# A change to a kernel

A Trainium2 kernel in Tile for eight cores. Each change is traced through the code before it is run; then its result is given, and at the end why.

## The inputs

From the reference program:

~~~python
D_MODEL = 2048
BATCH = 1
SEQ = 256
DEPTH = 2
RMS_EPS = 1e-5
HEAD_DIM = 64
SWA_Q_HEADS = (D_MODEL // 2) // HEAD_DIM
SWA_GQA_RATIO = 4
SWA_KV_HEADS = SWA_Q_HEADS // SWA_GQA_RATIO
SWA_GROUP = SWA_Q_HEADS // SWA_KV_HEADS
WINDOW = 128
BLOCK = 128
MLSTM_HEADS = 4
MLSTM_V_DIM = (D_MODEL // 2) // MLSTM_HEADS
MLSTM_QK_DIM = MLSTM_V_DIM // 2
MLSTM_CHUNK = 128
GATE_SOFTCAP = 15.0
FOX_HEAD_DIM = 128
FOX_HEADS = D_MODEL // FOX_HEAD_DIM
FOX_BLOCK = 128
FFN_HIDDEN = -(-(8 * D_MODEL) // (3 * 256)) * 256
EVEN_SIZES = (SWA_Q_HEADS * HEAD_DIM, SWA_KV_HEADS * HEAD_DIM, SWA_KV_HEADS * HEAD_DIM,
              MLSTM_HEADS * MLSTM_QK_DIM, MLSTM_HEADS * MLSTM_QK_DIM,
              MLSTM_HEADS * MLSTM_V_DIM, MLSTM_HEADS * MLSTM_V_DIM,
              MLSTM_HEADS, MLSTM_HEADS)
EVEN_IN = sum(EVEN_SIZES)
EVEN_MIX = SWA_Q_HEADS * HEAD_DIM + MLSTM_HEADS * MLSTM_V_DIM
FOX_IN = sum(FOX_SIZES)
FOX_MIX = FOX_HEADS * FOX_HEAD_DIM
def setup_float32(seed: int = 0) -> dict:
    key = jax.random.key(0)
    ks = jax.random.split(key, 18)
    f32 = jnp.float32
    n_even = (DEPTH + 1) // 2
    n_odd = DEPTH // 2
    nrm = lambda k, shape, s: s * jax.random.normal(k, shape, f32)
    return {
        'x': nrm(ks[0], (BATCH, SEQ, D_MODEL), 1.0),
        'norm_mix': 1.0 + nrm(ks[1], (DEPTH, D_MODEL), 0.02),
        'norm_ffn': 1.0 + nrm(ks[2], (DEPTH, D_MODEL), 0.02),
        'norm_final': 1.0 + nrm(ks[3], (D_MODEL,), 0.02),
        'w_in_even': nrm(ks[4], (n_even, D_MODEL, EVEN_IN), D_MODEL ** -0.5),
        'w_out_even': nrm(ks[5], (n_even, EVEN_MIX, D_MODEL), EVEN_MIX ** -0.5),
        'swa_sinks': nrm(ks[6], (n_even, SWA_Q_HEADS), 0.5),
        'mlstm_b_i': nrm(ks[7], (n_even, MLSTM_HEADS), 0.1),
        'mlstm_b_f': jax.random.uniform(ks[8], (n_even, MLSTM_HEADS), f32, 3.0, 6.0),
        'mlstm_head_gain': 1.0 + nrm(ks[9], (n_even, MLSTM_HEADS * MLSTM_V_DIM), 0.02),
        'w_in_odd': nrm(ks[10], (n_odd, D_MODEL, FOX_IN), D_MODEL ** -0.5),
        'fox_b_f': jax.random.uniform(ks[11], (n_odd, FOX_HEADS), f32, 1.0, 4.0),
        'w_out_odd': nrm(ks[12], (n_odd, FOX_MIX, D_MODEL), FOX_MIX ** -0.5),
        'w_gate': nrm(ks[13], (DEPTH, D_MODEL, FFN_HIDDEN), D_MODEL ** -0.5),
        'w_up': nrm(ks[14], (DEPTH, D_MODEL, FFN_HIDDEN), D_MODEL ** -0.5),
        'w_down': nrm(ks[15], (DEPTH, FFN_HIDDEN, D_MODEL), FFN_HIDDEN ** -0.5),
    }
def setup_float32(seed=0):
    import zlib
    import numpy as np
    out = dict(_drawn_inputs(seed))
    spreads = {}
    factors = {'norm_ffn': 2.854,
     'norm_final': 8.649,
     'swa_sinks': 2.866,
     'mlstm_b_i': 64.0,
     'mlstm_head_gain': 6.388}
    for name, (base, spread) in spreads.items():
        noise = np.random.default_rng([zlib.crc32(name.encode()), seed]).standard_normal(out[name].shape)
        drawn = base * np.exp(spread * noise) if base else spread * noise
        out[name] = __import__('jax').numpy.asarray(drawn.astype(out[name].dtype))
    for name, factor in factors.items():
        out[name] = (out[name] * factor).astype(out[name].dtype)
    return out
def setup_inputs():
    return {k: jnp.asarray(v).astype(jnp.bfloat16) for k, v in setup_float32(0).items()}
~~~

## The kernel

This version passes the check below.

~~~python
import numpy as np
import concourse.bass as bass
import concourse.tile as tile
from concourse import mybir
FP32 = mybir.dt.float32
BF = mybir.dt.bfloat16
ALU = mybir.AluOpType
ACTF = mybir.ActivationFunctionType
AX = mybir.AxisListType
GROUPS = [list(range(8))]
ALL = ("core_a", "core_b", "hbm")
D = 2048
P = 128
KT = 16
EPS = 1e-5
NEG = -1e30
def input_shard_spec():
    return {
        "swa_sinks": (None, ALL),
        "mlstm_head_gain": (None, ALL),
        "fox_b_f": (None, ALL),
        "w_out_odd": (None, ALL, None),
        "w_gate": (None, None, ALL),
        "w_up": (None, None, ALL),
        "w_down": (None, ALL, None),
    }
def _const_tables():
    i = np.arange(P)
    ident = np.eye(P, dtype=np.float32)
    tri_u = (i[:, None] <= i[None, :]).astype(np.float32)
    neg_tri_gt = -(i[:, None] > i[None, :]).astype(np.float32)
    q, k = i[:, None], i[None, :]
    mask_qk = np.where(k <= q, 0.0, NEG)
    mask_st = np.where(q <= k, 0.0, NEG)
    prev = np.where(k > q, -(q + P - k), NEG)
    own = np.where(k <= q, -(q - k), NEG)
    rest = np.concatenate([mask_qk, mask_st, prev, own, tri_u, neg_tri_gt], axis=1)
    row = np.zeros((8, 24), np.float32)
    om = np.zeros((8, P, 1), np.float32)
    for r in range(8):
        row[r, r // 2] = 1.0
        row[r, 8 + 4 + r // 2] = 1.0
        row[r, 16 + r % 2] = 1.0
        for j in range(2):
            row[r, 18 + j] = 2.0 ** (-8.0 * (2 * r + j + 1) / 16)
        om[r, 16 * r : 16 * r + 16] = 1.0
    return ident, rest.astype(np.float32), row, om.reshape(8 * P, 1)
class Kernel:
    def __init__(self, tc, ins, outs):
        self.tc, self.nc, self.ins, self.out = tc, tc.nc, ins, outs[0]
        self.dmas = []
    def after(self, ins, dep):
        self.tc.add_manual_dep(
            ins.ins,
            dep.ins.name,
            mybir.DependencyInfo(mybir.DependencyClass.Sync, mybir.DependencyReason.DATA),
            reason="bounded DMA queue",
        )
    def wdma(self, out, in_, gate=None, depth=3):
        ins = self.nc.sync.dma_start(out=out, in_=in_)
        if len(self.dmas) >= depth:
            self.after(ins, self.dmas[-depth])
        if gate is not None:
            self.after(ins, gate)
        self.dmas.append(ins)
        return ins
    def load_start(self):
        nc, ins, cp = self.nc, self.ins, self.cpool
        import ml_dtypes
        idn, rest, row, om = _const_tables()
        bf = lambda a: a.astype(ml_dtypes.bfloat16)
        t_id = nc.inline_tensor(bf(idn), name="ctab_ident")
        t_rest = nc.inline_tensor(bf(rest), name="ctab_rest")
        t_row = nc.inline_tensor(row, name="ctab_row")
        t_om = nc.inline_tensor(om, name="ctab_own")
        x = ins["x"]
        self.identt = cp.tile([P, P], BF, name="ident")
        self.ident = self.identt[:]
        self.xh = [self.xhp.tile([P, D], BF, name=f"xh{hf}") for hf in range(2)]
        nc.sync.dma_start(out=self.xh[0][:], in_=x[0, 0:P, :])
        nc.scalar.dma_start(out=self.ident, in_=t_id[:, :])
        w = ins["w_in_even"][0]
        self.win0 = self.winp.tile([P, KT, 904], BF, name="win", tag="win")
        wr = w.rearrange("(k p) c -> p k c", p=P)
        def ld(dst0, n, src):
            self.wdma(self.win0[:, :, dst0 : dst0 + n], wr[:, :, src], depth=4)
        self.pid = pid = nc.sync.partition_id()
        self.hid = hid = pid // 2
        ld(384, 8, slice(4608, 4616))
        nc.sync.dma_start(out=self.xh[1][:], in_=x[0, P : 2 * P, :])
        self.grow = cp.tile([32, 2, P], BF, name="grow")
        for j, nm in enumerate(("norm_mix", "norm_ffn")):
            nc.scalar.dma_start(out=self.grow[:, j, :], in_=ins[nm].rearrange("l (k p) -> (l k) p", p=P))
        self.cpc = cp.tile([P, 24], FP32, name="cpc")
        nc.sync.dma_start(out=self.cpc[:], in_=t_row[bass.ds(pid, 1), :].broadcast_to([P, 24]))
        ld(256, 128, bass.ds(hid * 128 + 1536, 128))
        self.cbf = cp.tile([P, 768], BF, name="cbf")
        nc.sync.dma_start(out=self.cbf[:], in_=t_rest[:, :])
        ld(392, 128, bass.ds(hid * 128 + 2048, 128))
        self.mask_qk = self.cbf[:, 0:128]
        self.mask_st = self.cbf[:, 128:256]
        self.dist = self.cbf[:, 256:512]
        ld(128, 64, bass.ds(hid * 64 + 1024, 64))
        ld(192, 64, bass.ds(hid * 64 + 1280, 64))
        ld(0, 128, bass.ds(pid * 128, 128))
        ld(520, 256, bass.ds(hid * 256 + 2560, 256))
        ld(776, 128, bass.ds(pid * 128 + 3584, 128))
        self.omask = cp.tile([P, 1], FP32, name="omask")
        nc.sync.dma_start(out=self.omask[:], in_=t_om[bass.ds(pid * P, P), :])
        g = nc.gpsimd
        self.wz = cp.tile([P, 512], BF, name="wz")
        g.memset(self.wz[:], 0.0)
        self.gb8 = cp.tile([P, 8], BF, name="gb8")
        g.dma_start(out=self.gb8[:, 0:4], in_=ins["mlstm_b_i"][0:1, :].broadcast_to([P, 4]))
        g.dma_start(out=self.gb8[:, 4:8], in_=ins["mlstm_b_f"][0:1, :].broadcast_to([P, 4]))
        self.sink = cp.tile([P, 2], BF, name="sink")
        g.dma_start(out=self.sink[:], in_=ins["swa_sinks"][0:1, :].broadcast_to([P, 2]))
        self.gain = cp.tile([P, 1], BF, name="gain")
        g.dma_start(out=self.gain[:], in_=ins["mlstm_head_gain"][0, :].rearrange("(p o) -> p o", o=1))
        self.foxb = cp.tile([P, 2], BF, name="foxb")
        g.dma_start(out=self.foxb[:], in_=ins["fox_b_f"][0:1, :].broadcast_to([P, 2]))
        self.gfin = cp.tile([16, D], BF, name="gfin")
        g.dma_start(out=self.gfin[:], in_=ins["norm_final"][0:D].rearrange("(o d) -> o d", o=1).broadcast_to([16, D]))
        g = nc.gpsimd
        self.va = [cp.tile([P, 257], BF, name=f"va{hf}") for hf in range(2)]
        for hf in range(2):
            g.memset(self.va[hf][:, 256:257], 1.0)
        self.mhalf = cp.tile([P, 1], FP32, name="mhalf")
        g.memset(self.mhalf[:], -0.5)
        self.qz, self.vz = [], []
        for hf in range(2):
            for lst, nm in ((self.qz, "qz"), (self.vz, "vz")):
                t = cp.tile([P, 384], BF, name=f"{nm}{hf}")
                g.memset(t[:], 0.0)
                lst.append(t)
        self.ones = cp.tile([P, P], FP32, name="ones")
        g.memset(self.ones[:], 1.0)
        self.nones = cp.tile([1, P], FP32, name="nones")
        g.memset(self.nones[:], -1.0)
        self.zrow = cp.tile([1, P], FP32, name="zrow")
        g.memset(self.zrow[:], 0.0)
        self.csh = cp.tile([P, 384], FP32, name="csh")
        self.tri_u = self.csh[:, 0:128]
        self.neg_tri_gt = self.csh[:, 128:256]
        self.i15 = self.csh[:, 256:384]
        self.gainf = cp.tile([P, 1], FP32, name="gainf")
        self.diag = cp.tile([P, P], BF, name="diag")
        self.wout, self.gu, self.dn = [None] * 2, [[], []], [[], []]
    def load_wo(self, l, gate=None):
        self.wout[l] = t = self.wop.tile([P, 2, D], BF, name=f"wo{l}", tag="wo")
        for j in range(2):
            if l == 0:
                src = self.ins["w_out_even"][0][bass.ds(self.pid * P + 1024 * j, P), :]
            else:
                src = self.ins["w_out_odd"][0][j * P : (j + 1) * P, :]
            self.wdma(t[:, j, :], src, gate)
    def load_gu(self, l, js, gate=None):
        g = self.ins["w_gate"][l].rearrange("(k p) c -> p k c", p=P)
        u = self.ins["w_up"][l].rearrange("(k p) c -> p k c", p=P)
        for j in js:
            t = self.gup.tile([P, 2, 1408], BF, name=f"gu{l}_{j}", tag="gu")
            self.wdma(t[:, :, 0:704], g[:, 2 * j : 2 * j + 2, :], gate)
            self.wdma(t[:, :, 704:1408], u[:, 2 * j : 2 * j + 2, :], gate)
            self.gu[l].append(t)
    def load_dn(self, l, js=range(6), gate=None):
        d = self.ins["w_down"][l]
        for j in js:
            n = min(P, 704 - j * P)
            t = self.dnp.tile([n, D], BF, name=f"dn{l}_{j}", tag="dn")
            self.wdma(t[:], d[j * P : j * P + n, :], gate)
            self.dn[l].append(t)
    def load_in1(self, gate=None):
        w = self.ins["w_in_odd"][0].rearrange("(k p) c -> p k c", p=P)
        self.win1 = self.winp.tile([P, KT, 770], BF, name="win", tag="win")
        pid = self.pid
        self.wdma(self.win1[:, :, 768:770], w[:, :, bass.ds(pid * 2 + 3 * D, 2)], gate)
        for j in (2, 0, 1):
            for kh in range(2):
                ks = slice(8 * kh, 8 * kh + 8)
                self.wdma(self.win1[:, ks, 256 * j : 256 * j + 256], w[:, ks, bass.ds(pid * 256 + j * D, 256)], gate)
    def mm(self):
        return self.pmm.tile([P, 512], FP32, name="mm", tag="mm")
    at = mm
    def trb(self):
        return self.ptr.tile([P, 1024], BF, name="trb", tag="trb")
    def casts(self):
        g = self.nc.gpsimd
        g.tensor_copy(self.csh[:, 0:256], self.cbf[:, 512:768])
        g.tensor_scalar(self.csh[:, 256:384], self.ident, 15.0, None, op0=ALU.mult)
        g.tensor_copy(self.gainf[:], self.gain[:])
    def gcols(self):
        nc = self.nc
        self.gcol = self.cpool.tile([P, 4, KT], FP32, name="gcol")
        ps = self.trb()
        for j in range(2):
            nc.tensor.transpose(ps[:, 32 * j : 32 * j + 32], self.grow[:, j, :], self.ident[0:32, 0:32])
        nc.vector.tensor_copy(
            self.gcol[:].rearrange("p (l j) k -> p j l k", l=2), ps[:, 0:64].rearrange("p (j l k) -> p j l k", j=2, l=2)
        )
    def warm(self, n):
        ps = self.mm()
        for _ in range(n):
            self.nc.tensor.matmul(ps[:], self.wz[:, 0:P], self.wz[:], start=True, stop=True)
    def norm_t(self, gi, hf):
        nc, xh = self.nc, self.xh[hf]
        xt = self.xtp.tile([P, KT, P], BF, name="xt", tag="xt")
        self.first = None
        for half in range(2):
            ps = self.trb()
            for k in range(8):
                kt = half * 8 + k
                t = nc.tensor.transpose(ps[:, k * P : (k + 1) * P], xh[:, kt * P : (kt + 1) * P], self.ident)
                self.first = self.first or t
            for q in range(2):
                k0 = half * 8 + q * 4
                gb = self.gcol[:, gi, k0 : k0 + 4].unsqueeze(2).broadcast_to([P, 4, P])
                nc.vector.tensor_tensor(
                    xt[:, k0 : k0 + 4, :], ps[:, q * 512 : q * 512 + 512].rearrange("p (k t) -> p k t", k=4), gb, op=ALU.mult
                )
        junk = self.jkp.tile([P, D], BF, name="junk", tag="junk")
        st = self.smp.tile([P, 6], FP32, name="st", tag=f"st{hf}")
        nc.scalar.activation(junk[:], xh[:], ACTF.Square, accum_out=st[:, 0:1])
        nc.vector.tensor_scalar(st[:, 1:2], st[:, 0:1], 1.0 / D, EPS, op0=ALU.mult, op1=ALU.add)
        nc.gpsimd.tensor_tensor(st[:, 2:3], st[:, 1:2], self.mhalf[:], op=ALU.pow)
        nc.vector.tensor_scalar(st[:, 3:4], st[:, 2:3], 0.5, None, op0=ALU.mult)
        nc.vector.tensor_tensor(st[:, 4:5], st[:, 2:3], st[:, 3:4], op=ALU.mult)
        return xt, st
    def proj(self, xt, w, c0, n, ps=None, o=0):
        ps = self.mm() if ps is None else ps
        for kt in range(KT):
            self.nc.tensor.matmul(ps[:, o : o + n], xt[:, kt, :], w[:, kt, c0 : c0 + n], start=(kt == 0), stop=(kt == KT - 1))
        return ps
    def swa(self, hf, nt, mix):
        nc, wk, sm = self.nc, self.wkp, self.smp
        xt, st = nt
        rstd = st[:, 2:3]
        ps = self.proj(xt, self.win0, 0, 256)
        qz, vz = self.qz[hf], self.vz[hf]
        head = lambda t: t[:].rearrange("p (a c) -> p a c", a=2)[:, :, 0:64]
        two = lambda a: a.unsqueeze(1).broadcast_to([P, 2, 64])
        kk = wk.tile([P, 128], BF, name="skk", tag=f"skk{hf}")
        nc.vector.tensor_scalar(
            head(qz), ps[:, 0:128].rearrange("p (a d) -> p a d", a=2), rstd, 0.125, op0=ALU.mult, op1=ALU.mult
        )
        nc.vector.tensor_scalar(kk[:].rearrange("p (a d) -> p a d", a=2), two(ps[:, 128:192]), rstd, None, op0=ALU.mult)
        nc.scalar.activation(head(vz), two(ps[:, 192:256]), ACTF.Copy, scale=rstd)
        yield
        pt = self.trb()
        for j, src in enumerate((qz[:, 0:128], qz[:, 128:256], kk[:])):
            nc.tensor.transpose(pt[:, j * P : (j + 1) * P], src, self.ident)
        qkt = wk.tile([P, 3, P], BF, name="sqkt", tag=f"sqkt{hf}")
        nc.scalar.copy(qkt[:], pt[:, 0:384].rearrange("p (a t) -> p a t", a=3))
        self.sk[hf] = qkt
        yield
        nb = hf + 1
        sc = self.at()
        for h in range(2):
            for b in range(nb):
                o = h * 256 + (b + 2 - nb) * P
                nc.tensor.matmul(sc[:, o : o + P], qkt[:, h, :], self.sk[b][:, 2, :], start=True, stop=True)
        lo = 0 if hf else P
        s = wk.tile([P, 2, 256], FP32, name="sc", tag=f"sc{hf}")
        for h in range(2):
            nc.vector.scalar_tensor_tensor(
                s[:, h, lo:256], self.dist[:, lo:256], self.cpc[:, 18 + h : 19 + h], sc[:, h * 256 + lo : h * 256 + 256],
                op0=ALU.mult, op1=ALU.add,
            )
        m = sm.tile([P, 12], FP32, name="sm", tag=f"sm{hf}")
        nc.vector.tensor_reduce(m[:, 0:2], s[:, :, lo:256], axis=AX.X, op=ALU.max)
        nc.vector.tensor_tensor(m[:, 2:4], m[:, 0:2], self.sink[:], op=ALU.max)
        nc.vector.tensor_scalar(m[:, 4:6], m[:, 2:4], -1.0, None, op0=ALU.mult)
        nc.vector.tensor_tensor(m[:, 6:8], self.sink[:], m[:, 2:4], op=ALU.subtract)
        p = wk.tile([P, 2, 256], BF, name="sp", tag=f"sp{hf}")
        for h in range(2):
            nc.scalar.activation(p[:, h, lo:256], s[:, h, lo:256], ACTF.Exp, bias=m[:, 4 + h : 5 + h], accum_out=m[:, 8 + h : 9 + h])
        nc.scalar.activation(m[:, 6:8], m[:, 6:8], ACTF.Exp)
        nc.vector.tensor_tensor(m[:, 10:12], m[:, 8:10], m[:, 6:8], op=ALU.add)
        nc.vector.reciprocal(m[:, 10:12], m[:, 10:12])
        for h in range(2):
            nc.vector.tensor_scalar(p[:, h, lo:256], p[:, h, lo:256], m[:, 10 + h : 11 + h], None, op0=ALU.mult)
        yield
        pt = self.trb()
        for h in range(2):
            for b in range(nb):
                o = (b + 2 - nb) * P
                nc.tensor.transpose(pt[:, h * 256 + b * P : h * 256 + b * P + P], p[:, h, o : o + P], self.ident)
        ptT = wk.tile([P, 2, 256], BF, name="spT", tag=f"spT{hf}")
        nc.vector.tensor_copy(ptT[:, :, 0 : nb * P], pt[:, 0:512].rearrange("p (a k) -> p a k", a=2)[:, :, 0 : nb * P])
        yield
        po = self.at()
        for h in range(2):
            for b in range(nb):
                nc.tensor.matmul(
                    po[:, 0:P], self.vz[b][:, h * P : h * P + P], ptT[:, h, b * P : b * P + P],
                    start=(h == 0 and b == 0), stop=(h == 1 and b == nb - 1),
                )
        nc.scalar.copy(mix[:, 0, :], po[:, 0:P])
        yield
    def gates(self):
        nc = self.nc
        g = self.gt
        nc.scalar.activation(g[:, 0:4], g[:, 4:8], ACTF.Tanh, scale=1.0 / 15.0)
        tf = g[:, 0:4].rearrange("p (h a) -> p h a", a=2)[:, :, 1:2]
        e = g[:, 8:10].unsqueeze(2)
        nc.scalar.activation(e, tf, ACTF.Exp, scale=-15.0)
        nc.scalar.activation(g[:, 10:12], g[:, 8:10], ACTF.Ln, bias=1.0)
    def mlstm(self, hf, nt, mix):
        nc, wk, sm = self.nc, self.wkp, self.smp
        xt, st = nt
        rstd = st[:, 2:3]
        ps = self.proj(xt, self.win0, 256, 136)
        g = sm.tile([P, 40], FP32, name="gates", tag=f"gates{hf}")
        G = lambda a, b=None: g[:, a : (b or a + 1)]
        nc.vector.scalar_tensor_tensor(G(0, 8), ps[:, 128:136], rstd, self.gb8[:], op0=ALU.mult, op1=ALU.add)
        oh = self.cpc[:, 0:16].rearrange("p (a k) -> p a k", a=2)
        nc.vector.tensor_tensor(
            G(8, 24).rearrange("p (a k) -> p a k", a=2), g[:, 0:8].unsqueeze(1).broadcast_to([P, 2, 8]), oh, op=ALU.mult
        )
        nc.vector.tensor_reduce(
            self.gt[:, 4 + 2 * hf : 6 + 2 * hf], G(8, 24).rearrange("p (a k) -> p a k", a=2), axis=AX.X, op=ALU.add
        )
        zi, sp = self.gt[:, 2 * hf : 2 * hf + 1], self.gt[:, 10 + hf : 11 + hf]
        qm = wk.tile([P, P], FP32, name="qm", tag=f"qm{hf}")
        qb = wk.tile([P, 3, P], BF, name="qb", tag=f"qb{hf}")
        nc.vector.tensor_scalar(qm[:], ps[:, 0:128], rstd, float(P) ** -0.5, op0=ALU.mult, op1=ALU.mult)
        nc.vector.tensor_copy(qb[:, 0, :], qm[:])
        yield
        self.proj(xt, self.win0, 392, 128, ps, 256)
        nc.vector.tensor_scalar(qb[:, 1, :], ps[:, 256:384], rstd, None, op0=ALU.mult)
        yield
        pg = self.at()
        nc.tensor.matmul(pg[:, 0:1], self.tri_u, sp, start=True, stop=True)
        nc.tensor.matmul(pg[0:1, 128:256], zi, self.i15, start=True, stop=False)
        nc.tensor.matmul(pg[0:1, 128:256], sp, self.tri_u, start=False, stop=True)
        nc.tensor.matmul(pg[0:1, 4:5], sp, self.ones[:, 0:1], start=True, stop=True)
        mr = sm.tile([1, 130], FP32, name="mrow", tag=f"mrow{hf}")
        init = self.mprev[0:1, 0:1] if hf else 0.0
        nc.vector.tensor_tensor_scan(mr[0:1, 0:128], pg[0:1, 128:256], self.zrow[:], init, op0=ALU.max, op1=ALU.add)
        nc.vector.tensor_copy(G(30), pg[:, 0:1])
        nc.vector.scalar_tensor_tensor(G(31), zi, 15.0, G(30), op0=ALU.mult, op1=ALU.add)
        if hf == 0:
            self.mprev = sm.tile([1, 2], FP32, name="mprev", tag="mprev")
            nc.vector.tensor_tensor(self.mprev[0:1, 0:1], mr[0:1, 127:128], pg[0:1, 4:5], op=ALU.subtract)
        yield
        pm = self.at()
        nc.tensor.matmul(pm[:, 0:1], mr[0:1, 0:128], self.ones[0:1, 0:1], start=True, stop=True)
        nc.tensor.matmul(pm[:, 128:256], self.nones[:], mr[0:1, 0:128], start=True, stop=False)
        nc.tensor.matmul(pm[:, 128:256], self.ident, self.mask_st, start=False, stop=True)
        src = mr[0:1, 127:128] if hf == 0 else self.mprev[0:1, 0:1]
        nc.tensor.matmul(pm[:, 2:3], self.ones[0:1, :], src, start=True, stop=True)
        dt = wk.tile([P, P], FP32, name="dt", tag=f"dt{hf}")
        nc.vector.tensor_copy(G(32), pm[:, 0:1])
        nc.vector.tensor_tensor(G(33), G(30), G(32), op=ALU.subtract)
        if hf == 0:
            nc.scalar.activation(G(34), pm[:, 2:3], ACTF.Exp, scale=-1.0, bias=G(31))
            nc.scalar.activation(dt[:], pm[:, 128:256], ACTF.Exp, bias=G(31))
            kw = wk.tile([P, P], BF, name="kw", tag="kw")
            nc.vector.tensor_scalar(kw[:], qb[:, 1, :], G(34), None, op0=ALU.mult)
        else:
            nc.vector.tensor_tensor(G(34), pm[:, 2:3], G(32), op=ALU.subtract)
            nc.scalar.activation(G(34), G(34), ACTF.Exp)
            nc.scalar.activation(dt[:], pm[:, 128:256], ACTF.Exp, bias=G(31))
            nc.vector.tensor_scalar(qb[:, 2, :], qm[:], G(34), None, op0=ALU.mult)
        nc.scalar.activation(G(33), G(33), ACTF.Exp)
        yield
        nq = 2 + hf
        pt = self.trb()
        for j in range(nq):
            nc.tensor.transpose(pt[:, j * P : (j + 1) * P], qb[:, j, :], self.ident)
        qt = wk.tile([P, 3, P], BF, name="qt", tag=f"qt{hf}")
        nc.scalar.copy(qt[:, 0:nq, :], pt[:, 0 : nq * P].rearrange("p (a t) -> p a t", a=nq))
        yield
        pv = self.proj(xt, self.win0, 520, 256)
        va = self.va[hf]
        nc.scalar.activation(va[:, 0:256], pv[:, 0:256], ACTF.Copy, scale=rstd)
        yield
        pk = self.at()
        nc.tensor.matmul(pk[:, 0:P], qt[:, 1, :], qt[:, 0, :], start=True, stop=True)
        pp = wk.tile([P, P], BF, name="pp", tag=f"pp{hf}")
        nc.vector.tensor_tensor(pp[:], pk[:, 0:P], dt[:], op=ALU.mult)
        yield
        pn = self.at()
        nc.tensor.matmul(pn[:, 0:257], pp[:], va[:], start=True, stop=(hf == 0))
        if hf:
            nc.tensor.matmul(pn[:, 0:257], qt[:, 2, :], self.cst[:], start=False, stop=True)
        else:
            pc = self.at()
            nc.tensor.matmul(pc[:, 0:257], kw[:], va[:], start=True, stop=True)
            self.cst = wk.tile([P, 257], BF, name="cst", tag="cst")
            nc.vector.tensor_copy(self.cst[:], pc[:, 0:257])
        junk = self.jkp.tile([P, 256], BF, name="junk2", tag="junk2")
        nc.scalar.activation(junk[:], pn[:, 0:256], ACTF.Square, accum_out=G(36))
        nc.vector.tensor_copy(G(35), pn[:, 256:257])
        nc.vector.scalar_tensor_tensor(G(35), G(35), -1.0, G(35), op0=ALU.mult, op1=ALU.max)
        nc.vector.tensor_tensor(G(35), G(35), G(33), op=ALU.max)
        nc.vector.scalar_tensor_tensor(G(35), G(35), 4.0 * EPS, G(35), op0=ALU.mult, op1=ALU.mult)
        t1 = wk.tile([P, P], FP32, name="t1", tag=f"t1{hf}")
        nc.vector.tensor_scalar(t1[:], pn[:, 0:128], self.cpc[:, 16:17], None, op0=ALU.mult)
        nc.vector.scalar_tensor_tensor(t1[:], pn[:, 128:256], self.cpc[:, 17:18], t1[:], op0=ALU.mult, op1=ALU.add)
        nc.vector.scalar_tensor_tensor(G(37), G(36), 4.0 / 256, G(35), op0=ALU.mult, op1=ALU.add)
        nc.gpsimd.tensor_tensor(G(37), G(37), self.mhalf[:], op=ALU.pow)
        yield
        po = self.proj(xt, self.win0, 776, 128)
        th = wk.tile([P, P], FP32, name="th", tag=f"th{hf}")
        nc.scalar.activation(th[:], po[:, 0:P], ACTF.Tanh, scale=st[:, 3:4])
        nc.vector.scalar_tensor_tensor(t1[:], th[:], 1.0, t1[:], op0=ALU.add, op1=ALU.mult)
        mem = wk.tile([P, P], BF, name="mem", tag=f"mem{hf}")
        nc.vector.tensor_scalar(mem[:], t1[:], G(37), None, op0=ALU.mult)
        yield
        pt = self.trb()
        nc.tensor.transpose(pt[:, 0:P], mem[:], self.ident)
        nc.scalar.activation(mix[:, 1, :], pt[:, 0:P], ACTF.Copy, scale=self.gainf[:])
        yield
    def fox(self, hf, nt, mix):
        nc, wk, sm = self.nc, self.wkp, self.smp
        xt, st = nt
        rstd = st[:, 2:3]
        pv = self.proj(xt, self.win1, 512, 258)
        g = sm.tile([P, 16], FP32, name="fg", tag=f"fg{hf}")
        nc.vector.scalar_tensor_tensor(g[:, 0:2], pv[:, 256:258], rstd, self.foxb[:], op0=ALU.mult, op1=ALU.add)
        nc.vector.scalar_tensor_tensor(g[:, 2:4], g[:, 0:2], -1.0, g[:, 0:2], op0=ALU.mult, op1=ALU.max)
        nc.vector.tensor_scalar(g[:, 4:6], g[:, 0:2], 0.0, None, op0=ALU.min)
        nc.scalar.activation(g[:, 6:8], g[:, 2:4], ACTF.Exp, scale=-1.0)
        nc.scalar.activation(g[:, 8:10], g[:, 6:8], ACTF.Ln, bias=1.0)
        v = wk.tile([P, 256], BF, name="fv", tag=f"fv{hf}")
        nc.scalar.activation(v[:], pv[:, 0:256], ACTF.Copy, scale=rstd)
        nc.vector.tensor_tensor(g[:, 10:12], g[:, 8:10], g[:, 4:6], op=ALU.subtract)
        spb = wk.tile([P, 2, P], FP32, name="spb", tag=f"spb{hf}")
        for h in range(2):
            nc.gpsimd.tensor_scalar(spb[:, h, :], self.ones[:], g[:, 10 + h : 11 + h], None, op0=ALU.mult)
        yield
        pq = self.proj(xt, self.win1, 0, 512)
        qk = wk.tile([P, 512], BF, name="fqk", tag=f"sc{hf}")
        nc.vector.tensor_scalar(qk[:, 0:256], pq[:, 0:256], rstd, float(P) ** -0.5, op0=ALU.mult, op1=ALU.mult)
        nc.scalar.activation(qk[:, 256:512], pq[:, 256:512], ACTF.Copy, scale=rstd)
        yield
        pt = self.trb()
        for j in range(4):
            nc.tensor.transpose(pt[:, j * P : (j + 1) * P], qk[:, j * P : (j + 1) * P], self.ident)
        qkt = wk.tile([P, 4, P], BF, name="fqkt", tag=f"fqkt{hf}")
        nc.vector.tensor_copy(qkt[:], pt[:, 0:512].rearrange("p (a t) -> p a t", a=4))
        self.fk[hf], self.fv[hf], self.fs[hf] = qkt, v, spb
        yield
        nb = hf + 1
        sc = self.at()
        for h in range(2):
            for b in range(nb):
                o = slice(h * 256 + b * P, h * 256 + b * P + P)
                own = b == hf
                nc.tensor.matmul(
                    sc[:, o], self.fs[b][:, h, :], self.tri_u if own else self.neg_tri_gt, start=True, stop=False
                )
                if own:
                    nc.tensor.matmul(sc[:, o], self.ident, self.mask_qk, start=False, stop=False)
                nc.tensor.matmul(sc[:, o], qkt[:, h, :], self.fk[b][:, 2 + h, :], start=False, stop=True)
        s3 = sc[:].rearrange("p (a k) -> p a k", a=2)[:, :, 0 : nb * P]
        m = sm.tile([P, 6], FP32, name="fm", tag=f"fm{hf}")
        nc.vector.tensor_reduce(m[:, 0:2], s3, axis=AX.X, op=ALU.max, negate=True)
        p = wk.tile([P, 2, 256], BF, name="fp", tag=f"sp{hf}")
        for h in range(2):
            nc.scalar.activation(
                p[:, h, 0 : nb * P], sc[:, h * 256 : h * 256 + nb * P], ACTF.Exp, bias=m[:, h : h + 1], accum_out=m[:, 2 + h : 3 + h]
            )
        nc.vector.reciprocal(m[:, 4:6], m[:, 2:4])
        for h in range(2):
            nc.vector.tensor_scalar(p[:, h, 0 : nb * P], p[:, h, 0 : nb * P], m[:, 4 + h : 5 + h], None, op0=ALU.mult)
        yield
        pt = self.trb()
        for h in range(2):
            for b in range(nb):
                o = h * 256 + b * P
                nc.tensor.transpose(pt[:, o : o + P], p[:, h, b * P : b * P + P], self.ident)
        ptT = wk.tile([P, 2, 256], BF, name="fpT", tag=f"spT{hf}")
        nc.vector.tensor_copy(ptT[:, :, 0 : nb * P], pt[:, 0:512].rearrange("p (a k) -> p a k", a=2)[:, :, 0 : nb * P])
        yield
        po = self.at()
        for h in range(2):
            for b in range(nb):
                nc.tensor.matmul(
                    po[:, h * P : h * P + P], self.fv[b][:, h * P : h * P + P], ptT[:, h, b * P : b * P + P],
                    start=(b == 0), stop=(b == nb - 1),
                )
        nc.scalar.copy(mix[:], po[:, 0:256].rearrange("p (a t) -> p a t", a=2))
        yield
    def new_part(self, hf):
        return self.ptp.tile([P, D], BF, name="part", tag=f"part{hf}")
    def evac(self, part, c, ps, hf, act=False):
        cs = slice(c * 512, c * 512 + 512)
        if act:
            self.nc.scalar.copy(part[:, cs], ps[:])
        else:
            self.nc.vector.scalar_tensor_tensor(
                part[:, cs], self.xh[hf][:, cs], self.omask[:], ps[:], op0=ALU.mult, op1=ALU.add
            )
    def outproj(self, l, mix, hf):
        nc, w = self.nc, self.wout[l]
        part = self.new_part(hf)
        for c in range(4):
            ps = self.mm()
            cs = slice(c * 512, c * 512 + 512)
            act = c % 2 == 0
            if act:
                nc.tensor.matmul(ps[:], self.diag[:], self.xh[hf][:, cs], start=True, stop=False)
            for k in range(2):
                nc.tensor.matmul(ps[:], mix[:, k, :], w[:, k, cs], start=(k == 0 and not act), stop=(k == 1))
            self.evac(part, c, ps, hf, act)
        return part
    def ffn(self, l, nt, hf, cut=7):
        nc, wk = self.nc, self.wkp
        xt, st = nt
        hm = wk.tile([P, 704], BF, name="hm", tag=f"hm{hf}")
        ht = wk.tile([P, 6, P], BF, name="ht", tag=f"ht{hf}")
        pt = None
        for c0, n in ((0, 512), (512, 192)):
            pg, pu = self.mm(), self.mm()
            for kt in range(KT):
                w = self.gu[l][kt // 2]
                for ps, o in ((pg, 0), (pu, 704)):
                    nc.tensor.matmul(
                        ps[:, 0:n], xt[:, kt, :], w[:, kt % 2, o + c0 : o + c0 + n], start=(kt == 0), stop=(kt == KT - 1)
                    )
                if c0 == 0 and kt == cut:
                    yield
                if c0 and kt == 11:
                    pt = self.trb()
                    for j in range(4):
                        nc.tensor.transpose(pt[:, j * P : (j + 1) * P], hm[:, j * P : (j + 1) * P], self.ident)
                    nc.vector.tensor_copy(ht[:, 0:4, :], pt[:, 0:512].rearrange("p (a t) -> p a t", a=4))
            th = wk.tile([P, 512], BF, name="gth", tag="gth")
            nc.scalar.activation(th[:, 0:n], pg[:, 0:n], ACTF.Tanh, scale=st[:, 3:4])
            t2 = wk.tile([P, 512], FP32, name="gt2", tag="gt2")
            nc.vector.scalar_tensor_tensor(t2[:, 0:n], th[:, 0:n], 1.0, pg[:, 0:n], op0=ALU.add, op1=ALU.mult)
            nc.vector.scalar_tensor_tensor(
                hm[:, c0 : c0 + n], pu[:, 0:n], st[:, 4:5], t2[:, 0:n], op0=ALU.mult, op1=ALU.mult
            )
            yield
        part = self.new_part(hf)
        self.parts[hf] = part
        dn = self.dn[l]
        lhs = [ht[:, j, :] for j in range(5)] + [ht[0:64, 5, :]]
        pss = [None] * 4
        def down(c, ks):
            if pss[c] is None:
                pss[c] = self.mm()
            for k in ks:
                nc.tensor.matmul(pss[c][:], lhs[k], dn[k][:, c * 512 : c * 512 + 512], start=(k == 0), stop=(k == 5))
        down(0, range(4))
        down(1, range(4))
        pt = self.trb()
        nc.tensor.transpose(pt[:, 0:P], hm[:, 512:640], self.ident)
        nc.tensor.transpose(pt[0:64, P : 2 * P], hm[:, 640:704], self.ident)
        nc.scalar.copy(ht[:, 4, :], pt[:, 0:P])
        nc.vector.tensor_copy(ht[0:64, 5, :], pt[0:64, P : 2 * P])
        yield
        down(2, range(4))
        for c in range(2):
            down(c, (4, 5))
            self.evac(part, c, pss[c], hf)
        down(2, (4, 5))
        self.evac(part, 2, pss[2], hf)
        yield
        down(3, range(6))
        self.evac(part, 3, pss[3], hf)
        yield
    def reduce(self, part, hf):
        tc = self.tc
        red = self.rdp.tile([16, D], BF, name="red", tag=f"red{hf}")
        with tc.collective(replica_groups=GROUPS, shared_outs=[red[:]], shared_ins=[part[:]], sems=1, stream=f"s{hf}") as cc:
            (r,) = cc.sems
            inc = cc.remote_dma_broadcast_einops(red[:], part[:], remote_sem=r, reduce="R (S t) c -> S t c", op=ALU.add)
            cc.wait_inc(r, inc, acquire=[red[:]], acquire_for_writing=[part[:]])
        return red
    def gather(self, src, hf):
        tc = self.tc
        dst = self.xhp.tile([P, D], BF, name=f"xh{hf}")
        with tc.collective(replica_groups=GROUPS, shared_outs=[dst[:]], sems=1, stream=f"s{hf}") as cc:
            (r,) = cc.sems
            inc = cc.remote_dma_broadcast_einops(dst[:], src[:], remote_sem=r, repeat="R t c -> S (R t) c")
            cc.wait_inc(r, inc, acquire=[dst[:]])
        return dst
    def exchange_steps(self, part, hf):
        tc = self.tc
        red = self.rdp.tile([16, D], BF, name="red", tag=f"red{hf}")
        dst = self.xhp.tile([P, D], BF, name=f"xh{hf}")
        with tc.collective(
            replica_groups=GROUPS, shared_outs=[red[:], dst[:]], shared_ins=[part[:]], sems=2, stream=f"s{hf}"
        ) as cc:
            r, g = cc.sems
            inc = cc.remote_dma_broadcast_einops(red[:], part[:], remote_sem=r, reduce="R (S t) c -> S t c", op=ALU.add)
            cc.wait_inc(r, inc, acquire=[red[:]], acquire_for_writing=[part[:]])
            yield
            inc = cc.remote_dma_broadcast_einops(dst[:], red[:], remote_sem=g, repeat="R t c -> S (R t) c")
            self.gathered = cc.triggers[-1]
            cc.wait_inc(g, inc, acquire=[dst[:]])
        self.xh[hf] = dst
    def exchange(self, part, hf):
        for _ in self.exchange_steps(part, hf):
            pass
    def finish(self, part, hf):
        tc, nc = self.tc, self.nc
        h = self.rdp.tile([16, D], BF, name="red", tag=f"red{hf}")
        full = self.xhp.tile([P, D], BF, name=f"xh{hf}")
        st = self.smp.tile([16, 3], FP32, name="fst", tag=f"fst{hf}")
        y = self.rdp.tile([16, D], BF, name="y", tag="y")
        with tc.collective(
            replica_groups=GROUPS, shared_outs=[h[:], full[:]], shared_ins=[part[:]], sems=2, stream=f"s{hf}"
        ) as cc:
            r, g = cc.sems
            inc = cc.remote_dma_broadcast_einops(h[:], part[:], remote_sem=r, reduce="R (S t) c -> S t c", op=ALU.add)
            cc.wait_inc(r, inc, acquire=[h[:]], acquire_for_writing=[part[:]])
            junk = self.jkp.tile([P, D], BF, name="junk", tag="junk")
            nc.scalar.activation(junk[0:16, :], h[:], ACTF.Square, accum_out=st[:, 0:1])
            hg = self.rdp.tile([16, D], BF, name="hg", tag="hg")
            nc.vector.tensor_tensor(hg[:], h[:], self.gfin[:], op=ALU.mult)
            nc.vector.tensor_scalar(st[:, 1:2], st[:, 0:1], 1.0 / D, EPS, op0=ALU.mult, op1=ALU.add)
            nc.gpsimd.tensor_tensor(st[:, 2:3], st[:, 1:2], self.mhalf[0:16, :], op=ALU.pow)
            nc.vector.tensor_scalar(y[:, 0:1536], hg[:, 0:1536], st[:, 2:3], None, op0=ALU.mult)
            nc.scalar.activation(y[:, 1536:D], hg[:, 1536:D], ACTF.Copy, scale=st[:, 2:3])
            inc = cc.remote_dma_broadcast_einops(full[:], y[:], remote_sem=g, repeat="R t c -> S (R t) c")
            cc.wait_inc(g, inc, acquire=[full[:]])
        nc.sync.dma_start(out=self.out[0, hf * P : (hf + 1) * P, :], in_=full[:])
    def run(self):
        tc, nc = self.tc, self.nc
        sb = lambda n, b: tc.sbuf_pool(name=n, bufs=b)
        with (
            sb("cst", 1) as self.cpool, sb("xh", 1) as self.xhp, sb("win", 1) as self.winp,
            sb("wo", 2) as self.wop, sb("gu", 8) as self.gup, sb("dn", 6) as self.dnp,
            sb("xt", 2) as self.xtp, sb("jk", 1) as self.jkp, sb("sm", 1) as self.smp,
            sb("wk", 1) as self.wkp, sb("pt", 1) as self.ptp, sb("rd", 1) as self.rdp,
            tc.psum_pool(name="pmm", bufs=6) as self.pmm,
            tc.psum_pool(name="ptr", bufs=2) as self.ptr,
        ):
            self.sk = [None] * 2
            self.parts = [None] * 2
            self.fk, self.fv, self.fs = [None] * 2, [None] * 2, [None] * 2
            with tc.manual_schedule(engines={mybir.EngineType.PE, mybir.EngineType.Pool, mybir.EngineType.Activation}):
                self.body()
    def body(self):
        nc, wk = self.nc, self.wkp
        mixes = lambda: [wk.tile([P, 2, P], BF, name="mix", tag=f"mix{hf}") for hf in range(2)]
        self.load_start()
        self.load_wo(0)
        self.load_gu(0, range(0, 5))
        self.gt = self.smp.tile([P, 12], FP32, name="gt", tag="gt")
        nt = [None, None]
        mix = mixes()
        self.warm(9)
        self.gcols()
        nt[0] = self.norm_t(0, 0)
        self.warm(4)
        nt[1] = self.norm_t(0, 1)
        self.warm(6)
        self.casts()
        A = self.mlstm(0, nt[0], mix[0])
        next(A)
        B = self.mlstm(1, nt[1], mix[1])
        next(B)
        self.gates()
        a, b = [self.swa(hf, nt[hf], mix[hf]) for hf in range(2)]
        for s in (A, B, A, B, a, A, a, A, A, a, A, B, A, A, b, a, A, b, a):
            next(s)
            if s is b:
                self.warm(2)
        nc.gpsimd.tensor_scalar(self.diag[:], self.ident, self.omask[:], None, op0=ALU.mult)
        self.exchange(self.outproj(0, mix[0], 0), 0)
        self.load_gu(0, range(5, 8), gate=self.gathered)
        self.load_dn(0, range(0, 2))
        for s in (B, b, B, B, b, B, B, b):
            next(s)
        nt[0] = self.norm_t(1, 0)
        f = self.ffn(0, nt[0], 0, 2)
        next(f)
        next(B)
        for s in (A, B, a, b):
            assert next(s, 1) == 1
        self.exchange(self.outproj(0, mix[1], 1), 1)
        self.load_dn(0, range(2, 6), gate=self.gathered)
        self.load_in1()
        for _ in f:
            pass
        nt[1] = self.norm_t(1, 1)
        self.exchange(self.parts[0], 0)
        self.load_wo(1, gate=self.gathered)
        f = self.ffn(0, nt[1], 1)
        next(f), next(f), next(f)
        nt[0] = self.norm_t(2, 0)
        self.load_gu(1, range(0, 4))
        mix = mixes()
        A = self.fox(0, nt[0], mix[0])
        next(A), next(A)
        next(f), next(A), next(f), next(A), next(f)
        self.exchange(self.parts[1], 1)
        self.load_gu(1, range(4, 8), gate=self.gathered)
        next(A), next(A)
        assert next(A, 1) == 1
        xa = self.exchange_steps(self.outproj(1, mix[0], 0), 0)
        next(xa)
        self.warm(16)
        nt[1] = self.norm_t(2, 1)
        assert next(xa, 1) == 1
        self.load_dn(1)
        B = self.fox(1, nt[1], mix[1])
        next(B), next(B)
        nt[0] = self.norm_t(3, 0)
        next(B), next(B)
        f = self.ffn(1, nt[0], 0)
        next(f)
        next(B), next(B)
        assert next(B, 1) == 1
        self.exchange(self.outproj(1, mix[1], 1), 1)
        for _ in f:
            pass
        nt[1] = self.norm_t(3, 1)
        self.finish(self.parts[0], 0)
        for _ in self.ffn(1, nt[1], 1):
            pass
        self.finish(self.parts[1], 1)
def kernel(tc, ins, outs):
    Kernel(tc, ins, outs).run()
~~~

## The check

Each version is built for the chip and then run in the instruction-level simulator with its race detector on. The run must end, and the outputs must be finite and agree with the reference within bounds. A version can fail by a data race, a semaphore race, a deadlock, NaN or inf, wrong values, a read of memory that it has not written, or a refusal by the build. The simulator fills memory that was never written with NaN and refuses most reads of bytes that still belong to an earlier tile. Tile gives a tile its slot at its first write; tiles of one tag take their slots in the order in which the code first writes them, while other ready work may be reordered; a deadlock over slots is found when the kernel is built.

## Change 1, to the kernel above

~~~diff
--- before.py
+++ after.py
@@ -34,7 +34,8 @@
     mask_st = np.where(q <= k, 0.0, NEG)
     prev = np.where(k > q, -(q + P - k), NEG)
     own = np.where(k <= q, -(q - k), NEG)
-    rest = np.concatenate([mask_qk, mask_st, prev, own, tri_u, neg_tri_gt], axis=1)
+    blk = (i[:, None] // 8 == i[None, :] // 8).astype(np.float32)
+    rest = np.concatenate([mask_qk, mask_st, prev, own, tri_u, neg_tri_gt, blk], axis=1)
     row = np.zeros((8, 24), np.float32)
     om = np.zeros((8, P, 1), np.float32)
     for r in range(8):
@@ -94,7 +95,7 @@
         self.cpc = cp.tile([P, 24], FP32, name="cpc")
         nc.sync.dma_start(out=self.cpc[:], in_=t_row[bass.ds(pid, 1), :].broadcast_to([P, 24]))
         ld(256, 128, bass.ds(hid * 128 + 1536, 128))
-        self.cbf = cp.tile([P, 768], BF, name="cbf")
+        self.cbf = cp.tile([P, 896], BF, name="cbf")
         nc.sync.dma_start(out=self.cbf[:], in_=t_rest[:, :])
         ld(392, 128, bass.ds(hid * 128 + 2048, 128))
         self.mask_qk = self.cbf[:, 0:128]
@@ -119,8 +120,10 @@
         g.dma_start(out=self.gain[:], in_=ins["mlstm_head_gain"][0, :].rearrange("(p o) -> p o", o=1))
         self.foxb = cp.tile([P, 2], BF, name="foxb")
         g.dma_start(out=self.foxb[:], in_=ins["fox_b_f"][0:1, :].broadcast_to([P, 2]))
-        self.gfin = cp.tile([16, D], BF, name="gfin")
-        g.dma_start(out=self.gfin[:], in_=ins["norm_final"][0:D].rearrange("(o d) -> o d", o=1).broadcast_to([16, D]))
+        self.gfin = cp.tile([P, 256], BF, name="gfin")
+        gf = ins["norm_final"][0:D].rearrange("(c f) -> c f", c=8)
+        for c in range(8):
+            g.dma_start(out=self.gfin[c::8, :], in_=gf[c : c + 1, :].broadcast_to([16, 256]))
         g = nc.gpsimd
         self.va = [cp.tile([P, 257], BF, name=f"va{hf}") for hf in range(2)]
         for hf in range(2):
@@ -139,10 +142,11 @@
         g.memset(self.nones[:], -1.0)
         self.zrow = cp.tile([1, P], FP32, name="zrow")
         g.memset(self.zrow[:], 0.0)
-        self.csh = cp.tile([P, 384], FP32, name="csh")
+        self.csh = cp.tile([P, 512], FP32, name="csh")
         self.tri_u = self.csh[:, 0:128]
         self.neg_tri_gt = self.csh[:, 128:256]
-        self.i15 = self.csh[:, 256:384]
+        self.i15 = self.csh[:, 384:512]
+        self.blk = self.csh[:, 256:384]
         self.gainf = cp.tile([P, 1], FP32, name="gainf")
         self.diag = cp.tile([P, P], BF, name="diag")
         self.wout, self.gu, self.dn = [None] * 2, [[], []], [[], []]
@@ -185,8 +189,8 @@
         return self.ptr.tile([P, 1024], BF, name="trb", tag="trb")
     def casts(self):
         g = self.nc.gpsimd
-        g.tensor_copy(self.csh[:, 0:256], self.cbf[:, 512:768])
-        g.tensor_scalar(self.csh[:, 256:384], self.ident, 15.0, None, op0=ALU.mult)
+        g.tensor_copy(self.csh[:, 0:384], self.cbf[:, 512:896])
+        g.tensor_scalar(self.csh[:, 384:512], self.ident, 15.0, None, op0=ALU.mult)
         g.tensor_copy(self.gainf[:], self.gain[:])
     def gcols(self):
         nc = self.nc
@@ -427,7 +431,7 @@
         nc.vector.tensor_tensor(g[:, 10:12], g[:, 8:10], g[:, 4:6], op=ALU.subtract)
         spb = wk.tile([P, 2, P], FP32, name="spb", tag=f"spb{hf}")
         for h in range(2):
-            nc.gpsimd.tensor_scalar(spb[:, h, :], self.ones[:], g[:, 10 + h : 11 + h], None, op0=ALU.mult)
+            nc.vector.tensor_scalar(spb[:, h, :], self.ones[:], g[:, 10 + h : 11 + h], None, op0=ALU.mult)
         yield
         pq = self.proj(xt, self.win1, 0, 512)
         qk = wk.tile([P, 512], BF, name="fqk", tag=f"sc{hf}")
@@ -598,25 +602,30 @@
             pass
     def finish(self, part, hf):
         tc, nc = self.tc, self.nc
-        h = self.rdp.tile([16, D], BF, name="red", tag=f"red{hf}")
+        h = self.rdp.tile([P, 256], BF, name="hfin", tag=f"hfin{hf}")
         full = self.xhp.tile([P, D], BF, name=f"xh{hf}")
-        st = self.smp.tile([16, 3], FP32, name="fst", tag=f"fst{hf}")
-        y = self.rdp.tile([16, D], BF, name="y", tag="y")
+        st = self.smp.tile([P, 3], FP32, name="fst", tag=f"fst{hf}")
+        y = self.rdp.tile([P, 256], BF, name="y", tag=f"y{hf}")
+        rows = lambda t: t[:].rearrange_multi_partition("(t c) f -> t c f", c=8)
+        cols = lambda t: t[:].rearrange("p (c f) -> p c f", c=8)
         with tc.collective(
             replica_groups=GROUPS, shared_outs=[h[:], full[:]], shared_ins=[part[:]], sems=2, stream=f"s{hf}"
         ) as cc:
             r, g = cc.sems
-            inc = cc.remote_dma_broadcast_einops(h[:], part[:], remote_sem=r, reduce="R (S t) c -> S t c", op=ALU.add)
+            inc = cc.remote_dma_broadcast_einops(
+                rows(h), cols(part), remote_sem=r, reduce="R (S t) c f -> S t c f", op=ALU.add
+            )
             cc.wait_inc(r, inc, acquire=[h[:]], acquire_for_writing=[part[:]])
-            junk = self.jkp.tile([P, D], BF, name="junk", tag="junk")
-            nc.scalar.activation(junk[0:16, :], h[:], ACTF.Square, accum_out=st[:, 0:1])
-            hg = self.rdp.tile([16, D], BF, name="hg", tag="hg")
-            nc.vector.tensor_tensor(hg[:], h[:], self.gfin[:], op=ALU.mult)
-            nc.vector.tensor_scalar(st[:, 1:2], st[:, 0:1], 1.0 / D, EPS, op0=ALU.mult, op1=ALU.add)
-            nc.gpsimd.tensor_tensor(st[:, 2:3], st[:, 1:2], self.mhalf[0:16, :], op=ALU.pow)
-            nc.vector.tensor_scalar(y[:, 0:1536], hg[:, 0:1536], st[:, 2:3], None, op0=ALU.mult)
-            nc.scalar.activation(y[:, 1536:D], hg[:, 1536:D], ACTF.Copy, scale=st[:, 2:3])
-            inc = cc.remote_dma_broadcast_einops(full[:], y[:], remote_sem=g, repeat="R t c -> S (R t) c")
+            junk = self.jkp.tile([P, 256], BF, name="junk2", tag="junk2")
+            nc.scalar.activation(junk[:], h[:], ACTF.Square, accum_out=st[:, 0:1])
+            ps = self.mm()
+            nc.tensor.matmul(ps[:, 0:1], self.blk, st[:, 0:1], start=True, stop=True)
+            nc.vector.tensor_scalar(st[:, 1:2], ps[:, 0:1], 1.0 / D, EPS, op0=ALU.mult, op1=ALU.add)
+            nc.gpsimd.tensor_tensor(st[:, 2:3], st[:, 1:2], self.mhalf[:], op=ALU.pow)
+            nc.vector.scalar_tensor_tensor(y[:], h[:], st[:, 2:3], self.gfin[:], op0=ALU.mult, op1=ALU.mult)
+            inc = cc.remote_dma_broadcast_einops(
+                cols(full), rows(y), remote_sem=g, repeat="R t c f -> S (R t) c f"
+            )
             cc.wait_inc(g, inc, acquire=[full[:]])
         nc.sync.dma_start(out=self.out[0, hf * P : (hf + 1) * P, :], in_=full[:])
     def run(self):
@@ -664,7 +673,7 @@
         nc.gpsimd.tensor_scalar(self.diag[:], self.ident, self.omask[:], None, op0=ALU.mult)
         self.exchange(self.outproj(0, mix[0], 0), 0)
         self.load_gu(0, range(5, 8), gate=self.gathered)
-        self.load_dn(0, range(0, 2))
+        self.load_dn(0)
         for s in (B, b, B, B, b, B, B, b):
             next(s)
         nt[0] = self.norm_t(1, 0)
@@ -674,35 +683,31 @@
         for s in (A, B, a, b):
             assert next(s, 1) == 1
         self.exchange(self.outproj(0, mix[1], 1), 1)
-        self.load_dn(0, range(2, 6), gate=self.gathered)
         self.load_in1()
         for _ in f:
             pass
         nt[1] = self.norm_t(1, 1)
         self.exchange(self.parts[0], 0)
         self.load_wo(1, gate=self.gathered)
-        f = self.ffn(0, nt[1], 1)
-        next(f), next(f), next(f)
+        for _ in self.ffn(0, nt[1], 1):
+            pass
+        self.load_gu(1, range(0, 2))
         nt[0] = self.norm_t(2, 0)
-        self.load_gu(1, range(0, 4))
+        self.exchange(self.parts[1], 1)
+        self.load_gu(1, range(2, 6), gate=self.gathered)
         mix = mixes()
         A = self.fox(0, nt[0], mix[0])
-        next(A), next(A)
-        next(f), next(A), next(f), next(A), next(f)
-        self.exchange(self.parts[1], 1)
-        self.load_gu(1, range(4, 8), gate=self.gathered)
-        next(A), next(A)
+        for _ in range(4):
+            next(A)
+        nt[1] = self.norm_t(2, 1)
+        B = self.fox(1, nt[1], mix[1])
+        next(B), next(A), next(A)
         assert next(A, 1) == 1
-        xa = self.exchange_steps(self.outproj(1, mix[0], 0), 0)
-        next(xa)
-        self.warm(16)
-        nt[1] = self.norm_t(2, 1)
-        assert next(xa, 1) == 1
+        self.exchange(self.outproj(1, mix[0], 0), 0)
+        self.load_gu(1, range(6, 8), gate=self.gathered)
         self.load_dn(1)
-        B = self.fox(1, nt[1], mix[1])
-        next(B), next(B)
+        next(B), next(B), next(B)
         nt[0] = self.norm_t(3, 0)
-        next(B), next(B)
         f = self.ffn(1, nt[0], 0)
         next(f)
         next(B), next(B)
~~~

### Trace

1. The diff, in order.
- `_const_tables`: `blk` is appended, so `rest` goes from [128,768] to [128,896].
- `cbf` becomes 896 wide.
- `gfin` goes from [16,2048] to [128,256], filled by eight Pool DMAs into `gfin[c::8, :]`.
- `csh` goes from 384 to 512 columns; `i15` moves to 384:512; `blk` takes 256:384.
- `casts` uses the new ranges.
- `fox`: `spb` moves from Pool to Vector.
- `finish`: `h`, `y`, `st` span 128 partitions. New tags are `hfin{hf}` and `y{hf}`, and `junk2` is reused. One `mm` PSUM bank and one matmul are added. Both remote DMAs use 4-D patterns.
- `body`: `load_dn(0)` is whole and early. `ffn(0,·,1)` runs to its end before `fox`. `gu1` loads split 2/4/2. The A and B steps are reordered, and `xa` and `warm(16)` go.

2. Constants. The concatenation puts `mask_qk` at 0, `mask_st` at 128, `prev` at 256, `own` at 384, `tri_u` at 512, `neg_tri_gt` at 640 and `blk` at 768. `self.dist = self.cbf[:, 256:512]` is unchanged. `g.tensor_copy(self.csh[:, 0:384], self.cbf[:, 512:896])` puts `tri_u` at 0, `neg_tri_gt` at 128 and `blk` at 256; the next line writes 384:512, which is `i15`. Does any reader precede `casts`? The first is `mlstm` step 3 (`self.tri_u`), after `next(A)`, itself after `self.casts()`. All 512 columns are written.

3. `gfin`. With c=0 the destination is partitions 0,8,…,120 (16 rows); c=3 gives 3,11,…,123; c=7 gives 7,…,127. Together they cover all 128. Partition 8t+c holds `norm_final[256c : 256c+256]`. The partition step of 8 lies in dim 0 of a DMA pattern. The rule that dim 0 must step one row is stated for compute operands; these are DMAs, and the compute read is the whole `self.gfin[:]`. The source row repeats, which a DMA source may do.

4. Layout in `finish`. `rows(h)` splits partitions as (t c), so p = 8t+c; `cols(part)` is [128,8,256]. `reduce="R (S t) c f -> S t c f"` matches S=8, t=16, so core S gets token 16S+t, chunk c, on partition 8t+c. That agrees with `gfin`. The return `repeat="R t c f -> S (R t) c f"` puts chunk c back at columns 256c of row 16R+t, so `full[:]` is again [128,2048] in token order.

5. Question: does `rows` step partitions in a non-leading dim? It does: t steps 8 partitions and c steps 1. The Trainium skill's DMA page warns that an ordinary SBUF-side DMA pattern of that kind mis-addresses, and exempts a destination walked through a DGE shape register. Here the view is not a plain `rearrange`; it is built by `rearrange_multi_partition`, a separate method whose name is for this case, and it goes to the remote einops builder. How that builder lowers it is left out of the printed lines. No printed line shows a single descriptor set carrying c as a within-row step. This remains the largest uncertainty.

6. Arithmetic in `finish`. `Square` with `accum_out=st[:, 0:1]` gives a 256-element sum per partition. `matmul(ps[:, 0:1], self.blk, st[:, 0:1])` sums the eight partitions with equal p//8, which are one token's eight chunks, and returns the sum on each. Both operands are fp32 in SBUF, the same form as `tri_u` with `sp`; the output is one fp32 column of one bank. `start=True` clears that bank's bits, and the group is a single matmul. Vector reads one PSUM input. `1.0 / D` is right for 2048. The Pool `pow` reads `st` and `mhalf[:]`, [128,1], both SBUF. `scalar_tensor_tensor` computes h·rstd·gfin with SBUF inputs all starting at partition 0.

7. Can the new matmul hang PE? PE is manually ordered, so `finish(self.parts[0], 0)` stalls PE before `ffn(1, nt[1], 1)` until `h` has arrived. That arrival needs every core's `parts[0]`, produced by the finished `for _ in f` loop ahead of it. It needs no part 1. Each core reaches its send without later PE work, so the stall ends. The six `mm` slots have earlier readers only.

8. Space. `gfin` drops 3584 bytes per partition; `cbf` adds 256 and `csh` 512. In `rd`, `hg` and the old `y` (8192) give way to two `hfin` and two `y` of 512 each. The sum shrinks.

9. `spb` on Vector: `ones` and `g[:, 10 + h : 11 + h]` are fp32 SBUF with a [P,1] scalar, legal there. `g[:, 10:12]` is also written on Vector; Tile supplies the same-engine wait from the tracked access. Its reader, the `sc` matmul, is tracked on the tile.

10. Weight slots. `load_dn(0)` fills six fresh `dn` slots before any reader. `load_gu(1, range(0, 2))` takes the slots of `gu0_0` and `gu0_1`, last read in `ffn(0, nt[1], 1)`, traced in full just above. `range(2, 6)` then `range(6, 8)` complete eight entries before `f = self.ffn(1, nt[0], 0)` starts. `load_dn(1)` reuses slots whose readers are already traced.

11. Queue cycles. The gate for `gu1_2` is the gather of `exchange(self.parts[1], 1)`, which needs `ffn(0)` and its weights, all issued earlier. The gate for `gu1_6` needs `outproj(1, mix[0], 0)`, hence `win1` and `wo1`, loaded before `gu1_0`. `win1` needs `win0` released by the A, B, a, b steps, which use no later load. No load waits for work that needs a later load.

12. `xt` has two slots: (1,0), (1,1), (2,0), (2,1), (3,0). (2,1) replaces (1,1), whose `ffn` is finished; (3,0) replaces (2,0), whose reader A is finished; B holds (2,1). The `st0` and `st1` tags turn over at the same points. `norm_t(2, 1)` reads `self.xh[1]` after `exchange(self.parts[1], 1)` has set it.

13. Generators. `fox` has six yields. A gets 4+2, then the assert; B gets 1+3+2, then the assert. B's fourth step, its score step, reads `self.fk[0]`, set in A's third step. `next(B)` before A's last two steps touches only hf=1 tags. A's `outproj` uses `mix[0]` after A's sixth step.

14. Removed waits. Dropping `xa` keeps the same collective body, merely not suspended. The removed `dn` gate only bounded traffic: those slots are fresh, and the `wdma` depth chain still stands.

15. Weighing. No race, cycle, unwritten read or illegal operand was found. The riskiest new access is the remote DMA through `rows(h)` and `rows(y)`; it is consistent with `gfin` and `blk`, and the dedicated `rearrange_multi_partition` call is what supports it. If that were mishandled, a refusal by the build or a misplaced write would come first. The forecast is a pass.

Verdict before the run: it passes the check (chance of passing: 78 in 100).

### Result

The version passed the check.

## Why change 1 passed

A near version read memory that it had not written, or went out of bounds:

~~~text
concourse.bass_interp.WorkerFailure: Worker process crashed during simulation: 1 (exit code 1), 2 (exit code 1), 3 (exit code 1), 4 (exit code 1), 5 (exit code 1), 6 (exit code 1), 7 (exit code 1), 8 (exit code 1)
Worker 1 raised ValueError: gfin_175: access pattern [[2048, 16], [1, 2048]] at element offset 0, with 2-byte elements, spans bytes [0, 4096) of each partition, counted from the tensor's first byte there, but the tensor's bytes there are [0, 512). On trn2 a run past the end does not wrap into the next partition: it lands on whatever is allocated after the tensor in the same one. Keep the access inside the tensor, or allocate one tensor that covers the whole range
[cut]
~~~

From that version to this one:

~~~diff
--- before.py
+++ after.py
@@ -123,5 +123,6 @@
         self.gfin = cp.tile([P, 256], BF, name="gfin")
         gf = ins["norm_final"][0:D].rearrange("(c f) -> c f", c=8)
-        g.dma_start(out=self.gfin[:].rearrange("(t c) f -> t c f", c=8), in_=gf.unsqueeze(0).broadcast_to([16, 8, 256]))
+        for c in range(8):
+            g.dma_start(out=self.gfin[c::8, :], in_=gf[c : c + 1, :].broadcast_to([16, 256]))
         g = nc.gpsimd
         self.va = [cp.tile([P, 257], BF, name=f"va{hf}") for hf in range(2)]
~~~

The place where this could most easily have broken is the spread of `norm_final` over 128 partitions of `gfin`, a [128, 256] bf16 tile. The lines that keep it right are `for c in range(8):` with `self.gfin[c::8, :]`. Each DMA steps partitions in dim 0 only (16 partitions, 8 apart) and each row stays inside its 512 bytes. c = 0..7 covers all 128 partitions, with chunk c on partition 8t+c, as `y` needs.

The near version wrote all of it in one DMA through `rearrange("(t c) f -> t c f", c=8)`. The message shows what became of that: `[[2048, 16], [1, 2048]]`. 2048 elements is 8 rows of 256, so t still steps partitions, but c (256 × 8) merged with f into one run of 2048 elements, 4096 bytes in a partition that holds 512.

The rule is in the Trainium skill's DMA rules: partitions come from dim 0 alone, and a longer run continues in the same partition. The message states the second half.

The other multi-partition views, `rows(h)` and `rows(y)`, use `rearrange_multi_partition`, whose lowering is not printed. The passing run shows the simulator accepts them; the chip was not run.

The trace in hindsight. The forecast was right. Step 3 decided it: partition step 8 in dim 0, 16 rows per DMA, all 128 covered. Step 13 is false where it says `next(B)` "touches only hf=1 tags": `proj` also takes a slot of the shared six-slot tag `mm`. That is harmless here, since `pv` is read out within the same step. Recounted and correct: the byte figures of step 8 (3584, 256, 512, 8192) and the six yields of step 13. Steps 5 and 15 rested on the unprinted lowering of `rearrange_multi_partition`; the result settles that doubt for the simulator only.

To carry over. When a change lays a row vector over partitions as (t c), check that every plain SBUF-side DMA steps partitions in its leading dim only, and that its run fits the tile's bytes per partition; a plain `rearrange` that splits the partition axis fails this.
